# A change to a kernel

A Trainium2 kernel in raw Bass. Each change is traced through the code before it is run; then its result is given, and at the end why.

## The inputs

From the reference program:

~~~python
D_MODEL = 2048
BATCH = 1
SEQ = 512
DEPTH = 1
HEAD_DIM = 64
DIFF_HEADS = D_MODEL // 4 // (2 * HEAD_DIM)
FOX_HEADS = D_MODEL // 4 // HEAD_DIM
NSA_HEADS = D_MODEL // 2 // HEAD_DIM
NSA_GROUPS = 4
NSA_HPG = NSA_HEADS // NSA_GROUPS
CMP_BLOCK = 32
CMP_STRIDE = 16
CMP_HIDDEN = 256
SEL_BLOCK = 64
SEL_TOPK = 16
WINDOW = 512
QBLK = 128
NUM_BUCKETS = 32
MAX_DISTANCE = 128
N_GROUPS = 8
EXPERTS_PER_GROUP = 8
N_EXPERTS = N_GROUPS * EXPERTS_PER_GROUP
TOP_K_EXPERTS = 2
D_EXPERT = D_MODEL // 8
MOE_CHUNK = 128
RMS_EPS = 1e-6
NEG_INF = -1e30
SEL_FORCE = 1e4
D_IN = sum(SPLIT_SIZES)
D_MIX = DIFF_HEADS * 2 * HEAD_DIM + FOX_HEADS * HEAD_DIM + NSA_HEADS * HEAD_DIM
kernel_name = "hybrid_diff_fox_nsa_hmoe"
_drawn_inputs = setup_inputs
def setup_inputs(seed: int = 0) -> dict:
    key = jax.random.key(seed)
    ks = jax.random.split(key, 24)
    def nrm(k, shape, scale):
        return jax.random.normal(k, shape, jnp.float32) * scale
    return {
        "x": nrm(ks[0], (BATCH, SEQ, D_MODEL), 1.0),
        "ln1": 1.0 + nrm(ks[1], (DEPTH, D_MODEL), 0.02),
        "w_in": nrm(ks[2], (DEPTH, D_MODEL, D_IN), D_MODEL ** -0.5),
        "diff_lambda": nrm(ks[3], (DEPTH, 4, HEAD_DIM), 0.1),
        "diff_subln": 1.0 + nrm(ks[4], (DEPTH, 2 * HEAD_DIM), 0.02),
        "fox_bf": 1.0 + 3.0 * jax.random.uniform(ks[5], (DEPTH, FOX_HEADS), jnp.float32),
        "cmp_pos_k": nrm(ks[6], (DEPTH, CMP_BLOCK, HEAD_DIM), 0.1),
        "cmp_w1_k": nrm(ks[7], (DEPTH, CMP_BLOCK * HEAD_DIM, CMP_HIDDEN), (CMP_BLOCK * HEAD_DIM) ** -0.5),
        "cmp_w2_k": nrm(ks[8], (DEPTH, CMP_HIDDEN, HEAD_DIM), CMP_HIDDEN ** -0.5),
        "cmp_pos_v": nrm(ks[9], (DEPTH, CMP_BLOCK, HEAD_DIM), 0.1),
        "cmp_w1_v": nrm(ks[10], (DEPTH, CMP_BLOCK * HEAD_DIM, CMP_HIDDEN), (CMP_BLOCK * HEAD_DIM) ** -0.5),
        "cmp_w2_v": nrm(ks[11], (DEPTH, CMP_HIDDEN, HEAD_DIM), CMP_HIDDEN ** -0.5),
        "t5_table": nrm(ks[12], (NUM_BUCKETS, DIFF_HEADS + NSA_HEADS), 0.5),
        "w_out": nrm(ks[13], (DEPTH, D_MIX, D_MODEL), D_MIX ** -0.5),
        "ln2": 1.0 + nrm(ks[14], (DEPTH, D_MODEL), 0.02),
        "router_group_w": nrm(ks[15], (DEPTH, D_MODEL, N_GROUPS), D_MODEL ** -0.5),
        "router_group_b": nrm(ks[16], (DEPTH, N_GROUPS), 0.01),
        "router_expert_w": nrm(ks[17], (DEPTH, D_MODEL, N_EXPERTS), D_MODEL ** -0.5),
        "router_expert_b": nrm(ks[18], (DEPTH, N_EXPERTS), 0.01),
        "w_gate": nrm(ks[19], (DEPTH, N_EXPERTS, D_MODEL, D_EXPERT), D_MODEL ** -0.5),
        "w_up": nrm(ks[20], (DEPTH, N_EXPERTS, D_MODEL, D_EXPERT), D_MODEL ** -0.5),
        "w_down": nrm(ks[21], (DEPTH, N_EXPERTS, D_EXPERT, D_MODEL), D_EXPERT ** -0.5),
        "ln_f": 1.0 + nrm(ks[22], (D_MODEL,), 0.02),
    }
def setup_inputs(seed=0):
    import zlib
    import numpy as np
    out = dict(_drawn_inputs(seed))
    spreads = {}
    factors = {'diff_lambda': 8.0,
     'diff_subln': 13.616,
     'cmp_pos_k': 42.181,
     'router_group_b': 16.552,
     'router_expert_b': 27.818,
     'ln_f': 7.974,
     'cmp_w1_k': 2.998,
     'cmp_w2_k': 2.75,
     'cmp_pos_v': 4.65,
     'ln2': 5.193}
    for name, (base, spread) in spreads.items():
        noise = np.random.default_rng([zlib.crc32(name.encode()), seed]).standard_normal(out[name].shape)
        drawn = base * np.exp(spread * noise) if base else spread * noise
        out[name] = __import__('jax').numpy.asarray(drawn.astype(out[name].dtype))
    for name, factor in factors.items():
        out[name] = (out[name] * factor).astype(out[name].dtype)
    return out
~~~

## The kernel

This version passes the check below. Parts that the changes do not touch are left out, as marked.

~~~python
import math
from contextlib import ExitStack
import numpy as np
import concourse.bass as bass
from concourse import mybir
F32 = mybir.dt.float32
F32R = mybir.dt.float32r
BF16 = mybir.dt.bfloat16
I32 = mybir.dt.int32
U32 = mybir.dt.uint32
ALU = mybir.AluOpType
ACT = mybir.ActivationFunctionType
# ... lines 13 to 15 left out
T = 512
NT = T // P
KT = D // P
# ... lines 19 to 36 left out
D_EXPERT = D // 8
# ... lines 38 to 47 left out
CAP = 64
# ... lines 49 to 57 left out
C_RANK = C_IOTA + CAP
# ... lines 59 to 71 left out
ALL = [(g, kind, HEADS[g][1], pr, qb) for g in range(len(HEADS)) for kind, pr, qb in STEPS[HEADS[g][0]]]
START = [[step[0] for step in ALL].index(g) for g in range(len(HEADS))] + [len(ALL)]
FOX0, NSA0 = START[UNITS], START[2 * UNITS]
LOOK = 3
# ... lines 76 to 112 left out
def fillings():
    out = [([], []) for _ in range(len(ALL))]
    for g in range(len(HEADS) - 1):
        lo, hi = max(START[g] - LOOK, 0), START[g + 1] - LOOK
        slots = [(n, half) for n in range(lo, hi) for half in range(2 if len(STEPS[HEADS[g][0]]) == NT else 1)]
# ... lines 118 to 128 left out
        places, at = len(slots) - turns, 0
        for j, i in enumerate(tiles):
            parts = (j + 1) * places // len(tiles) - j * places // len(tiles)
            assert parts > 0
            for a in range(parts):
                n, half = slots[at]
                out[n][half].append((i, a * KT // parts, (a + 1) * KT // parts, False))
                at += 1
            if COLUMNS[i][1] == "v":
                n, half = slots[at]
                out[n][half].append((i, KT, KT, True))
                at += 1
        assert at == len(slots)
# ... lines 142 to 149 left out
def split_parts():
    places = [(n, half) for n in range(len(ALL)) for half in range(2)]
    begins, ends = {}, {}
    for z, (n, half) in enumerate(places):
        for tile, lo, hi, turns in FILL[n][half]:
            if lo == 0:
                begins[tile] = z
            if lo < hi == KT or turns:
                ends[tile] = z
    out = {place: [] for place in places}
    for i in range(SPLIT_V, ALL_TILES):
        window = [z for z in range(ends[i - 2] + (2 if COLUMNS[i - 2][1] == "k" else 1), begins[i]) if places[z][0] < NSA0 or places[z][1] == 1]
        window = window[:-1] if len(window) > 3 else window
        for part in range(4):
            out[places[window[part * len(window) // 4]]].append((i, part))
    return out
SPLIT_V = FIRST[9] + 1
SPLITS = split_parts()
OUT_V = ALL_TILES + NT + 1
for a in range(NT + 1):
    for part in range(4):
        step = OUT_FIRST - LOOK * 2 + part if a == 0 else OUT_FIRST + NT * (a - 1) + min(part, 2)
        SPLITS[step, 1].append((ALL_TILES + a, part))
PASSES = T // CAP
PER = PER_GROUP
SLOTS = 6
CHUNKS = 3 * E_ALL
ONCE = (SLOTS,)
# ... lines 178 to 184 stand in the diff
    return max((i for i in range(j) if turn[i] == turn[j]), default=None)
assert 2 * CAP == P and CHUNKS % SLOTS == 0 and PER % 2 == 0
LOAD_ORDER = [(0, 0), (0, 1)] + [load for e in range(1, E_ALL - 2) for load in ((e, 0), (e, 1), (e - 1, 2))]
LOAD_ORDER += [(E_ALL - 3, 2)] + [(e, kind) for e in range(E_ALL - 2, E_ALL) for kind in range(3)]
LOAD_PLACE = {load: n for n, load in enumerate(LOAD_ORDER)}
QUARTERED = ((9, 10), (11, 12))
def slot_of(n):
    return None if n in ONCE else n if n < SLOTS else (n - len(ONCE)) % FAST_SLOTS
def loads_before(n):
    return sum(signals_of(i) for i in range(n) if slot_of(i) == slot_of(n))
def signals_of(n):
    return 4 if any(n in pair for pair in QUARTERED) else 1
def user_before(n):
    return LOAD_ORDER[max(i for i in range(n) if slot_of(i) == slot_of(n))]
assert [user_before(n) for pair in QUARTERED for n in pair] == [(e, kind) for e in range(2) for kind in range(2)]
PIECES = (CHUNKS - 6, CHUNKS - 5, CHUNKS - 3, CHUNKS - 2)
SLOT_LOADS = [sum(signals_of(i) for i in range(CHUNKS - 1) if slot_of(i) == s and i not in PIECES) for s in range(FAST_SLOTS)]
assert [LOAD_ORDER[n] for n in PIECES] == [(e, kind) for e in range(E_ALL - 2, E_ALL) for kind in range(2)]
OUT_OF_RANGE = 4096
def constants():
# ... lines 205 to 228 left out
    c[:, C_IOTA:C_RANK] = np.arange(CAP)
    c[:, C_RANK:C_TOK] = rank
    c[:, C_TOK:C_ROWS] = t.T
    c[:, C_ROWS:] = np.where(rank < CAP, rank, -5000.0)
# ... lines 233 to 263 left out
def hybrid_block_moe_kernel(nc, x_in, ln1, w_in, diff_lambda, diff_subln, fox_bf, cmp_pos_k, cmp_w1_k,
# ... lines 265 to 267 left out
    with ExitStack() as ctx:
# ... lines 269 to 277 left out
        KB = 256
        X0, HT0, MIX0, RING0, AT0, END = 0, 32 * KB, 64 * KB, 96 * KB, 128 * KB, 188 * KB
        arena, rounded = {}, {}
        for name, a, b in (("x", X0, HT0), ("ht", HT0, MIX0), ("mix", MIX0, RING0), ("ring", RING0, AT0), ("at", AT0, END)):
# ... lines 282 to 284 left out
        def region(at, *shape, memory=arena):
            n = int(np.prod(shape))
            (a, whole), = [(a, t) for (a, b), t in memory.items() if a <= at and at + n <= b]
            flat = whole[:, at - a:at - a + n]
# ... lines 289 to 312 left out
        q_live = [[region(AT0 + at * KB, T) for at in (10, 16)], [region(AT0 + at * KB, T) for at in (20, 24)]]
        k_live = [[region(AT0 + at * KB, T) for at in (12, 18)], [region(AT0 + at * KB, T) for at in (22, 26)]]
        v_live = [region(AT0 + at * KB, NT, P) for at in (14, 28, 30)]
# ... lines 316 to 322 left out
        xT = region(HT0, 2, KT, HALF)
# ... lines 324 to 327 left out
        pick = region(RING0 + 28 * KB, PER * CAP)
# ... lines 329 to 348 left out
        at = [0]
        def tiny(*shape):
            n = int(np.prod(shape))
            a = small[:, at[0]:at[0] + n]
            at[0] += n
# ... lines 354 to 381 left out
        ln2_sb = tiny(KT)
# ... lines 383 to 406 left out
        row_hot = region(AT0, NT, P)
        slot_hot = region(AT0 + 2 * KB, 2, NT, CAP)
        y_low = region(AT0, 2, T, memory=rounded)
        spread = [region(AT0 + 4 * KB + KB // 2 + k * P, P, memory=rounded) for k in range(2)]
        logits = region(AT0 + 4 * KB + KB // 2, NT, N_GROUPS + E_ALL)
        tops = region(AT0 + 5 * KB + 3 * KB // 4, 2, NT, E_ALL)
        top1, top2 = tops[:, 0], tops[:, 1]
        marks = region(AT0 + 7 * KB + 3 * KB // 4, 2, NT, 2 * E_ALL)
        e_log = region(RING0 + 24 * KB, NT, E_ALL)
        cand = region(RING0 + 25 * KB, NT, E_ALL)
        cand2 = region(RING0 + 25 * KB, 2, NT, E_ALL)
        slots1 = region(RING0 + 27 * KB, NT, E_ALL)
        strip_sb = region(AT0 + 4 * KB, STRIP)
        negc_sb = region(AT0 + 6 * KB, T)
        banks = psum("banks", [P, 8, T])
        S = banks[:, 0:4, :].rearrange("p (a b) t -> p a b t", a=2)
        PT = banks[:, 4:6, :]
        O = banks[:, 6, :].rearrange("p (a b c) -> p a b c", a=2, b=2)
        PJ = banks[:, 7, :]
        acc = banks[:, 0:4, :]
        first_banks = (banks[:, 6, :], PJ, banks[:, 2, :], banks[:, 3, :])
        first_places = (banks[:, 6, :], banks[:, 2, :], banks[:, 3, :], banks[:, 0, :])
        RSTD = D_EXPERT + 2 * CAP
        whole_banks = (banks[:, 6, :], PJ, PT[:, 0, :], PT[:, 1, :])
        gu_bank = (PJ, banks[:, 6, :])
        def ends_all(c, g, e8):
            return isinstance(c, int) and isinstance(g, int) and (g, e8) == (N_GROUPS - 1, PER - 1)
        def in_pieces(c, g, e8):
            return isinstance(c, int) and isinstance(g, int) and g == N_GROUPS - 1 and e8 >= PER - 2
        def fast(c):
            return isinstance(c, int)
        def picks_ahead(c, g):
            return g * 2 * KT + (FIRST_MORE * KT if g else 0) if fast(c) else (c * N_GROUPS + g) * KT + N_GROUPS * KT + FIRST_MORE * KT
        def copies_ahead(c, g):
            return g * KT + (FIRST_MORE * KT // 2 if g else 0) if fast(c) else ((c * N_GROUPS + g) * (KT // 2) + N_GROUPS * KT // 2
                                                                               + FIRST_MORE * KT // 2)
        def half_after(g, h):
            return h * (KT // 2) + (FIRST_MORE * KT // 2 if h and not g else 0)
        def begins_all(c, g):
            return isinstance(c, int) and isinstance(g, int) and g == 0
        unit0 = {FIRST[0] + 1: S[:, 0, 0, :], FIRST[0] + 2: S[:, 1, 0, :]}
        lam_tmp = sb("lam_tmp", [P, 2, HD])
        g_tmp = sb("g_tmp", [P, 6, NT, N_GROUPS])
# ... lines 450 to 501 left out
        rstd_copied, own_slots, pick_ready, picked = (sem("rstd_copied"), sem("own_slots"),
                                                           sem("pick_ready"), sem("picked"))
        xT_a, xT_v = sem("xT_a"), sem("xT_v")
# ... lines 505 to 539 left out
        def _(sp):
            smalls = [
# ... lines 542 to 552 left out
                (ln2_sb, ln2[0].rearrange("(p k) -> p k", k=KT)),
            ]
            assert len(smalls) == N_SMALLS
            def load(n):
                if n >= RING:
                    sp.wait_ge(projected, n - RING + 1)
                at = 0
                for col, width in COLUMNS[n][2]:
                    sp.dma_start(ring[n % RING][:, :, at:at + width], w_cols[:, :, col:col + width])\
                      .then_inc(landed[n % RING], 16)
                    at += width
# ... lines 564 to 610 left out
            def load_quarters(pair):
                for k in range(4):
                    part = slice(k * KT // 4 * D_EXPERT, (k + 1) * KT // 4 * D_EXPERT)
                    for n in pair:
# ... lines 615 to 621 left out
                        sp.dma_start(chunk[s][:, part], sources[kind][:, e, part]).then_inc(ex_in[s], 16)
# ... lines 623 to 672 left out
            def load_pieces(pair):
                for k in range(4):
                    part = slice(k * KT // 4 * D_EXPERT, (k + 1) * KT // 4 * D_EXPERT)
                    for n in pair:
# ... lines 677 to 679 left out
                        sp.dma_start(chunk[slot_of(n)][:, part], sources[kind][:, e, part]).then_inc(piece_in[e - E_ALL + 2][k], 16)
# ... lines 681 to 702 left out
            with sp.If(most > CAP):
# ... lines 704 to 713 left out
        def _(pool):
# ... lines 715 to 725 left out
            def gather(c, g, i, b):
# ... lines 727 to 729 left out
                if begins_all(c, g):
# ... lines 731 to 734 left out
                if begins_all(c, g):
# ... lines 736 to 762 left out
            with pool.If(most > CAP):
# ... lines 764 to 768 left out
        def _(pe):
            mm = nc.tensor.matmul
# ... lines 771 to 783 left out
            def project_half(tokens, lo, hi):
                for k in range(lo, hi):
                    for i, (w, h) in enumerate(((w_high[0], hT_high), (w_low[0], hT_high), (w_high[0], hT_low))):
                        ins = mm(PJ[0:MISC, tokens], w[:, k, 0:MISC], h[:, k, tokens],
# ... lines 788 to 800 left out
            def project(n, out, lo, hi, width=P):
                if lo == 0 and n < SPLIT_V:
                    pe.wait_ge(w_split, n + 1)
                elif lo == 0:
                    pe.wait_ge(w_split_v, n - SPLIT_V + 1)
                high, low = w_high[n % 2], w_low[n % RING]
                for k in range(lo, hi):
                    for i, (w, h) in enumerate(((high, hT_high), (low, hT_high), (high, hT_low))):
                        ins = mm(out, w[:, k, 0:width], h[:, k, :], start=k == 0 and i == 0, stop=k == KT - 1 and i == 2)
                if hi == KT:
                    ins.then_inc(projected, 1)
            def project_unit(n, lo, hi):
                if lo == 0:
# ... lines 814 to 816 left out
                project(n, PJ[:], lo, hi)
# ... lines 818 to 827 left out
            mm(Oflat[0:T5_HEADS, 0:STRIP], tab_sb[:], consts[0:BUCKETS + 1, C_BUCKET:C_BUCKET + STRIP],
# ... lines 829 to 840 left out
            for t in range(NT):
                for i in range(t + 1):
                    ins = mm(PT[:, 0, t * FOX_HEADS:(t + 1) * FOX_HEADS], tri[:, 3 * P:4 * P] if i == t else ones,
# ... lines 844 to 848 left out
            for a in range(4):
                kv, half = a // 2, a % 2
                for k in range(KT):
                    ins = mm(H[:, a, :], w1[kv][:, k, half * P:(half + 1) * P],
# ... lines 853 to 861 left out
            for half in range(2):
                ins = mm(Oflat[:, 0:GROUPS * N_CMP], w2k_sb[:, half, :, :].rearrange("p a d -> p (a d)"),
                         gl_h[:, 0, half, :], start=half == 0, stop=half == 1)
            for g in range(GROUPS):
                for half in range(2):
                    ins = mm(Oflat[0:N_CMP, P + g * HD:P + (g + 1) * HD], gl_h[:, 1, half, g * N_CMP:(g + 1) * N_CMP],
# ... lines 868 to 871 left out
            def scores(n):
# ... lines 873 to 879 left out
                for half in range(2):
                    rows = slice(half * HD, (half + 1) * HD)
                    cols = slice(qb * P, (qb + 1) * P)
                    if kind == "cmp":
                        for p2 in range(2):
                            ins = mm(S[:, par, half, p2 * CMP_PAD:(p2 + 1) * CMP_PAD], q[p2][rows, cols],
                                     kcT[rows, u, :], start=True, stop=True)
                    elif kind != "both":
                        W = (qb + 1) * P
                        ins = mm(S[:, par, half, 0:W], q[pr][rows, cols], keys[kind == "win"][rows, 0:W],
                                 start=True, stop=True)
                if kind == "both":
                    W = (qb + 1) * P
                    for win in range(2):
                        for half in range(2):
                            rows = slice(half * HD, (half + 1) * HD)
                            ins = mm(S[:, par, half, win * W:(win + 1) * W], q[pr][rows, cols], keys[win][rows, 0:W],
# ... lines 897 to 912 left out
            def values(n):
# ... lines 914 to 923 left out
                if kind == "diff":
                    for kb in range(qb + 1):
                        ins = mm(O[:, par, 0, :], pT[:, 0, kb * P:(kb + 1) * P], v[:, kb, :],
                                 start=kb == 0, stop=kb == qb)
                else:
                    if kind in ("slc", "both"):
                        mm(O[:, pr, 0, :], vblk[:, u, pr * P:(pr + 1) * P], cmp_pT, start=True, stop=False)
                    blocks = [(part, kb) for part in (("slc", "win") if kind == "both" else (kind,)) for kb in range(qb + 1)]
                    for j, (part, kb) in enumerate(blocks):
                        for half in range(2):
                            rows = slice(half * HD, (half + 1) * HD)
                            cols = {"fox": rows, "slc": slice(0, HD), "win": slice(HD, P)}[part]
                            o = O[rows, par if kind == "fox" else pr, 0, :]
                            ins = mm(o, v[:, kb, cols], pT[:, half, j * P:(j + 1) * P],
                                     start=kind == "fox" and kb == 0, stop=part != "slc" and kb == qb)
                ins.then_inc(outs_ready, 1)
            def fill(n, half):
                for tile, lo, hi, turns in filling(n, half):
                    if lo < hi:
                        project_unit(tile, lo, hi)
# ... lines 944 to 948 left out
            def out_products(out, n, t, first, last):
                c, (w_hi, w_lo) = OUT_LIST[n - ALL_TILES][1], piece(n)
                for i in range(4):
                    for k, (a, b) in enumerate(((mixT_high_r, w_hi), (mixT_high_r, w_lo), (mixT_low_r, w_hi))):
                        ins = mm(out, a[:, 4 * c + i, t * P:(t + 1) * P], b[:, i, :],
# ... lines 954 to 974 left out
            for n in range(ALL_STEPS):
# ... lines 976 to 978 left out
                filled = any(lo < hi for _, lo, hi, _ in filling(n, 0))
# ... lines 980 to 1030 left out
            def add_logits(t):
                pe.wait_ge(x2_copied, 4 * t + 4)
                for k in range(KT):
                    ins = mm(PJ[:, t * R:(t + 1) * R], hT[:, k, t * P:(t + 1) * P], rw_sb[:, k, :],
# ... lines 1035 to 1042 left out
            def place_rows(c):
                pe.wait_ge(row_hot_ready, c + 1)
                fence(c)
                for t in range(NT):
                    ins = mm(acc[:, 2, 0:2 * N_GROUPS], row_hot[:, t, :], placed[:, t, :], start=t == 0, stop=t == NT - 1)
                ins.then_inc(rows_ready2, 1)
            def place_slots(c):
                pe.wait_ge(slots1_ready, c + 1)
                fence(c)
                for t in range(NT):
                    ins = mm(acc[:, 0, 0:E_ALL], row_hot[:, t, :], slots1[:, t, :], start=t == 0, stop=t == NT - 1)
                ins.then_inc(slots_ready, 1)
            def place_marks(c):
                pe.wait_ge(marks_ready, c + 1)
                fence(c)
                for j in range(2 * NT):
                    for side in range(2):
                        ins = mm(acc[side * CAP:(side + 1) * CAP, 1, 0:2 * E_ALL], slot_hot[:, j // NT, j % NT, :],
                                 marks[:, j // NT, j % NT, :], start=j == 0, stop=j == 2 * NT - 1)
                ins.then_inc(spread_ready, 1)
            def keep_busy(n):
                for k in range(n):
                    mm(Oflat[:, 0:P], hT[:, k % (KT // 2), 0:P], ident, start=True, stop=True)
            keep_busy(8)
            pe.wait_ge(group_ready, 1)
            for t in range(NT):
                for i in range(t + 1):
                    ins = mm(acc[:, 3, t * N_GROUPS:(t + 1) * N_GROUPS], before_b[:] if i == t else ones_b[:],
                             group_hot[:, i, :], start=i == 0, stop=i == t)
            for i in range(NT):
                ins = mm(acc[:, 3, NT * N_GROUPS:(NT + 1) * N_GROUPS], ones_b[:], group_hot[:, i, :],
# ... lines 1074 to 1076 left out
            place_rows(0)
            keep_busy(11)
            pe.wait_ge(chosen_ready, 1)
            for t in range(NT):
                for i in range(t + 1):
                    ins = mm(PT[:, 1, t * E_ALL:(t + 1) * E_ALL], before_b[:] if i == t else ones_b[:],
                             chosen[:, i, :], start=i == 0, stop=i == t)
            for i in range(NT):
                ins = mm(PT[:, 0, 0:E_ALL], ones_b[:], chosen[:, i, :], start=i == 0, stop=i == NT - 1)
            ins.then_inc(ranks_ready, 1)
            keep_busy(4)
            place_slots(0)
            keep_busy(6)
            first_rows = xg[0].rearrange("r (p k) -> r k p", k=KT)
            def pick_first(part, j):
                lo, hi = FIRST_PARTS[part]
                if j == 0:
                    pe.wait_ge(first_picks, part + 1)
                if part == 0 and j == 0:
                    pe.wait_ge(idx_ready, 1)
                    pe.wait_ge(xg_in[0], 16)
                at = part * KT + j - len(first_places)
                if at >= 0:
                    pe.wait_ge(xT_v if at % 2 else xT_a, at // 2 + 1)
                mm(first_places[j % 4][:, 0:hi - lo], first_rows[:, j, :], pick[:, lo:hi], start=True, stop=True).then_inc(picked, 1)
            def pick_half(g, h):
                pe.wait_ge(pick_ready, g + 1)
                rows = xg[g % 2].rearrange("r (p k) -> r k p", k=KT)
                if not h:
                    pe.wait_ge(xg_in[g % 2], g // 2 * 16 + 16)
                for j in range(KT):
                    if j == TURN4.index(0):
                        pe.wait_ge(hid_done, g * PER + PER // 2 * h)
                    if j == TURN4.index(2):
                        pe.wait_ge(y_v, 2 * (g * PER + PER // 2 * h - 1) - 1)
                    if j == TURN4.index(3):
                        pe.wait_ge(y_v, 2 * (g * PER + PER // 2 * h - 1))
                    i = last_user(TURN4, j)
                    if i is not None:
                        pe.wait_ge(xT_v if i % 2 else xT_a, copies_ahead(0, g) + half_after(g, h) + i // 2 + 1)
                    slots = pick[:, h * HALF:(h + 1) * HALF]
                    mm(whole_banks[TURN4[j]][:, 0:HALF], rows[:, j, :], slots, start=True, stop=True).then_inc(picked, 1)
            def pick_rows(c, g, i, b, first):
                done = c * N_GROUPS + g
                place = first_banks if first else whole_banks
                pe.wait_ge(pick_ready, done + 1)
# ... lines 1123 to 1126 left out
                for j in range(KT):
# ... lines 1128 to 1131 left out
                    at = last_user(TURN4, j)
                    if at is not None:
                        pe.wait_ge(xT_v if at % 2 else xT_a, copies_ahead(c, g) + (at // 2 + 1))
                    fence(c, g)
                    mm(place[TURN4[j]], rows[:, j, :], pick, start=True, stop=True).then_inc(picked, 1)
            def chunk_landed(c, g, e8, kind):
                slot = (3 * e8 + kind) % SLOTS
                before = (c - 1) * (CHUNKS // SLOTS) + g * (3 * PER // SLOTS) + (SLOT_LOADS[slot] + (3 * e8 + kind) // SLOTS)
                if isinstance(c, int):
                    n = LOAD_PLACE[g * PER + e8, kind]
                    if n in ONCE:
                        pe.wait_ge(once_in, 32)
                        return [part[:, k * D_EXPERT:(k + 1) * D_EXPERT] for part in second_gate for k in range(KT // 2)]
# ... lines 1145 to 1150 left out
            def spread_result(c, g, e8):
# ... lines 1152 to 1155 left out
                for m in range(2):
                    pe.wait_ge(y_v, e * 2 + (m + 1))
                    fence(c, g)
                    for part in (y_high, y_low):
                        for side in range(2):
                            rows = slice(side * CAP, (side + 1) * CAP)
                            ins = mm(acc[:, 2 * m + side, :], spread[e8 % 2][rows, :], part[rows, m, :],
                                     start=e8 == 0 and part is y_high, stop=e8 == PER - 1 and part is y_low)
# ... lines 1164 to 1166 left out
            def gate_up(c, g, e8):
# ... lines 1168 to 1174 left out
                if begins_all(c, g) and any(e8 * CAP == lo for lo, _ in FIRST_PARTS[1:]):
                    picks, done = -1, KT // 2
                if e8 == 0 and not fast(c):
                    pe.wait_ge(xT_a, done + 8)
                    pe.wait_ge(xT_v, done + 8)
                if picks is not None and (g or e8 >= PER // 2):
                    i = max(j for j in range(KT) if TURN4[j] == 1)
                    pe.wait_ge(xT_v if i % 2 else xT_a, done + i // 2 + 1)
                fence(c, g)
                def root_of_slots():
                    for i in range(PER):
                        ins = mm(place[0:CAP, RSTD + i * N_GROUPS:RSTD + (i + 1) * N_GROUPS], pick[:, i * CAP:(i + 1) * CAP],
                                 row_rstd, start=True, stop=True)
                    return ins
                if e8 == 0 and not begins_all(c, g):
                    root_of_slots()
                for j in range(KT):
                    if picks is not None:
                        pe.wait_ge(xT_v if j % 2 else xT_a, done + j // 2 + 1)
                    if j % 4 == 0 and in_pieces(c, g, e8):
                        pe.wait_ge(piece_in[e8 - PER + 2][j // 4], 32)
                    if begins_all(c, g) and e8 == 0 and j + len(first_places) < KT:
                        pick_first(0, j + len(first_places))
                    x = xT[:, 0 if fast(c) else e8 // 4, j, e8 % 4 * CAP:(e8 % 4 + 1) * CAP]
                    mm(place[0:CAP, 0:D_EXPERT], x, gate[j], start=j == 0, stop=j == KT - 1)
                    ins = mm(place[CAP:2 * CAP, 0:D_EXPERT], x, up[j], start=j == 0, stop=j == KT - 1)
                    if begins_all(c, g) and e8 < len(QUARTERED) and j % 4 == 3 and j < KT - 1:
                        ins.then_inc(quarter_used, 1)
                if e8 == 0 and begins_all(c, g):
                    pe.wait_ge(pick_ready, 1)
                    ins = root_of_slots()
                ins.then_inc(gu_done, 1)
            def turn_hidden(c, g, e8):
                pe.wait_ge(hid_done, c * E_ALL + g * PER + e8 + 1)
                fence(c, g)
                for j in range(2):
                    ins = nc.tensor.transpose(gu_bank[e8 % 2][:, D_EXPERT + j * CAP:D_EXPERT + (j + 1) * CAP],
                                              hid[0:CAP, j:D_EXPERT:2], ident[0:CAP, 0:CAP])
                ins.then_inc(hid_transposed, 1)
            def down_product(c, g, e8):
                e = c * E_ALL + g * PER + e8
                down = chunk_landed(c, g, e8, 2)
                pe.wait_ge(hidT_done, e + 1)
                pe.wait_ge(y_v, e * 2)
                fence(c, g)
                for m in range(2):
                    if ends_all(c, g, e8):
                        pe.wait_ge(tail_in[m], 16)
                    for j in range(2):
                        for side in range(2):
                            ins = mm(PT[side * CAP:(side + 1) * CAP, m, :], hidT[:, j, :],
# ... lines 1226 to 1238 left out
            def group(c, g, i, b, begins, final):
                for e8 in range(PER):
                    if in_pieces(c, g, e8):
                        finish_expert(c, g, e8 - 1, begins)
                        gate_up(c, g, e8)
                        continue
                    gate_up(c, g, e8)
                    if begins_all(c, g) and e8 == 0:
                        for part in range(1, len(FIRST_PARTS)):
                            for j in range(KT):
                                pick_first(part, j)
                        place_marks(c)
                    if e8:
                        finish_expert(c, g, e8 - 1, begins)
                    elif not begins:
                        finish_expert(c, g - 1, PER - 1, False)
                    if e8 == PER // 2 - 1 and fast(c):
                        pick_half(g, 1)
                if final:
                    finish_expert(c, g, PER - 1, begins)
                    spread_result(c, g, PER - 1)
                elif fast(c):
                    pick_half(g + 1, 0)
                else:
                    pick_rows(c, g + 1, i + b, 1 - b, False)
            for j in range(len(first_places)):
                pick_first(0, j)
            for g in range(N_GROUPS):
                group(0, g, g // 2, g % 2, g == 0, g == N_GROUPS - 1)
            pe.wait_ge(most_ready, 1)
            most = pe.value_load(most_i[0:1, 0:1], min_val=0, max_val=T)
            with pe.If(most > CAP):
                with pe.Fori(1, PASSES + 1) as c:
                    place_rows(c)
                    place_slots(c)
                    place_marks(c)
                    pick_rows(c, 0, 0, 0, True)
                    group(c, 0, 0, 0, True, False)
                    group(c, 1, 0, 1, False, False)
                    with pe.Fori(1, N_GROUPS // 2 - 1) as i:
                        for b in range(2):
                            group(c, i * 2 + b, i, b, False, False)
                    group(c, N_GROUPS - 2, N_GROUPS // 2 - 1, 0, False, False)
                    group(c, N_GROUPS - 1, N_GROUPS // 2 - 1, 1, False, True)
            with pe.Else():
                pe.wait_ge(most_ready, 1)
        @block.scalar
        def _(act):
# ... lines 1287 to 1291 left out
            def round_tile(n):
# ... lines 1293 to 1296 left out
                fn(w_high[n % 2][:, :, 0:width], ring[n % RING][:, :, 0:width], ACT.Copy).then_inc(w_rounded, 1)
# ... lines 1298 to 1300 left out
            def round_rows(t):
                for j in range(4):
                    g = 4 * t + j
                    act.wait_ge(hT_transposed, g + 1)
                    fn(hT_high[:, 4 * j:4 * j + 4, t * P:(t + 1) * P],
                       S[:, g // 2 % 2, g % 2, :].rearrange("p (a b) -> p a b", a=4), ACT.Copy).then_inc(hT_rounded, 1)
# ... lines 1307 to 1323 left out
            def take_out(n):
                g, name, _ = COLUMNS[n]
                if name == "misc":
                    act.wait_ge(projected, n + 1)
                    fn(turning[0:MISC, :], PJ[0:MISC, :], ACT.Copy).then_inc(staged_a, 1)
# ... lines 1329 to 1333 left out
                if name == "v":
                    fn(turning, PJ[:], ACT.Copy).then_inc(staged_a, 1)
# ... lines 1336 to 1338 left out
                if name == "k":
                    for half in range(2):
                        ins = fn(k_live[g % 2][0][half * HD:(half + 1) * HD, :], PJ[0:HD, :], ACT.Copy)
                else:
                    ins = fn(q_live[g % 2][name == "q1"], unit0.get(n, PJ[:]), ACT.Copy, scale=SIGN[kind] * SCALE)
                ins.then_inc(staged_a, 1)
            def take_turned(n):
# ... lines 1346 to 1349 left out
                fn(v_live[g % 3].rearrange("p t n -> p (t n)"), PJ[:], ACT.Copy).then_inc(staged_a, 1)
# ... lines 1351 to 1355 left out
            fn(strip_sb[0:T5_HEADS, :], Oflat[0:T5_HEADS, 0:STRIP], ACT.Copy, scale=-1.0).then_inc(strip_copied, 1)
            def copy_kv(j):
                act.wait_ge(projected, 2 + j)
                for e in range(2):
                    ins = fn(kv2[0:HD, 2 * j + e, :], S[e * HD:(e + 1) * HD, j // 2, j % 2, :], ACT.Copy)
# ... lines 1361 to 1364 left out
            fn(fg[:].rearrange("p t n -> p (t n)"), PJ[:, 0:NT * MISC], ACT.Copy).then_inc(staged_a, 1)
            act.wait_ge(staged_a, 2)
            fn(gates, fg[:, :, FOX_HEADS:], ACT.Exp, scale=-1.0).then_inc(g_exp, 1)
# ... lines 1368 to 1371 left out
            fn(fz[:, 1], fz[:, 1], ACT.Exp, scale=-1.0).then_inc(f_exp, 1)
# ... lines 1373 to 1383 left out
            fn(negc_sb[0:FOX_HEADS, :], PT[0:FOX_HEADS, 1, :], ACT.Copy, scale=-1.0).then_inc(cum_copied_a, 1)
            act.wait_ge(gelu_in, 1)
            fn(gl_a, gl_a, ACT.Tanh, scale=math.sqrt(2 / math.pi)).then_inc(gelu_tanh, 1)
            act.wait_ge(projected, K0 + 1)
            round_after(K0)
            def exps(n):
# ... lines 1390 to 1394 left out
                if kind == "cmp":
                    ins = fn(probs[:, par, 0, 0:P].rearrange("p (h n) -> p h n", h=2), S[:, par, :, 0:2 * CMP_PAD],
                             ACT.Exp, scale=-1.0)
                elif kind == "both":
                    W = (qb + 1) * P
                    for half in range(2):
                        for win in range(2):
                            keys = slice(win * W, (win + 1) * W)
                            ins = fn(probs[:, par, half, keys], S[:, par, half, keys], ACT.Exp,
                                     bias=nmx_both[:, par, half, win:win + 1], scale=SIGN[kind],
                                     accum_out=rsum_both[:, par, half, win:win + 1])
                else:
                    for half in range(2):
                        ins = fn(probs[:, par, half, 0:(qb + 1) * P], S[:, par, half, 0:(qb + 1) * P], ACT.Exp,
                                 bias=nmx[:, par, half:half + 1], scale=SIGN[kind], accum_out=rsum[:, par, half:half + 1])
                ins.then_inc(exp_done, 1)
            def copy_pT(n):
# ... lines 1412 to 1416 left out
                fn(cmp_pT if kind == "cmp" else pT[:, 0, 0:w], PT[:, 0, 0:w], ACT.Copy).then_inc(pT_copied_a, 1)
# ... lines 1418 to 1422 left out
            def take_outs(n, half):
                for tile, lo, hi, _ in filling(n, half):
                    if lo < hi == KT:
# ... lines 1426 to 1432 left out
            def turn_next(n):
                return n < ALL_STEPS and any(turns and lo == KT for _, lo, _, turns in filling(n, 0))
            def out_copy(n):
# ... lines 1436 to 1440 left out
                if kind == "diff":
                    ins = fn(diff_rows[:, qb, u * P:(u + 1) * P], O[:, n % 2, 0, :], ACT.Copy)
                elif kind == "fox":
                    ins = fn(mixT[:, UNITS + u, cols], O[:, n % 2, 0, :], ACT.Copy)
                else:
                    ins = fn(mixT[:, 2 * UNITS + 2 * u + pr, cols], O[:, pr, 0, :], ACT.Copy)
                ins.then_inc(out_done, 1)
            def round_mix(c, t):
                act.wait_ge(out_done, OUTS[START[4 * c] if c < 3 else ALL_STEPS])
                cols = slice(t * P, (t + 1) * P)
                fn(mixT_high_r[:, 4 * c:4 * c + 4, cols], mixT[:, 4 * c:4 * c + 4, cols], ACT.Copy).then_inc(mix_high, 1)
# ... lines 1452 to 1481 left out
            for u, bank in enumerate((PT[:, 0, :], PT[:, 1, :], PJ[:], Oflat)):
                act.wait_ge(diff_turned, u + 1)
                fn(mixT_high_r[:, u, :], bank, ACT.Copy).then_inc(diff_high, 1)
# ... lines 1485 to 1487 left out
            def turn_copy(g):
                t, j = divmod(g, 4)
                act.wait_ge(x2_transposed, g + 1)
                fn(hT[:, 4 * j:4 * j + 4, t * P:(t + 1) * P], turn_banks[j].rearrange("p (a b) -> p a b", a=4), ACT.Copy)\
# ... lines 1492 to 1505 left out
            for g in range(4, 4 * NT):
                turn_copy(g)
                if g == 4 + NT:
                    for t in range(NT):
                        root(ss[:, t:t + 1], NT + 2 + t)
            act.wait_ge(g_max, 1)
            fn(g_tmp[:, 1], g_tmp[:, 0], ACT.Exp).then_inc(g_exped, 1)
            def copy_picked(c, g, first):
                place = first_banks if first else whole_banks
                for j in range(0, KT, 2):
                    act.wait_ge(picked, picks_ahead(c, g) + (j + 1))
                    fn(xT[:, :, j, :], place[TURN4[j]].rearrange("p (h s) -> p h s", h=2), ACT.Copy, scale=ln2_sb[:, j:j + 1])\
                        .then_inc(xT_a, 1)
            def copy_half(g, h):
                for j in range(0, KT, 2):
                    act.wait_ge(picked, picks_ahead(0, g) + 2 * half_after(g, h) + j + 1)
                    fn(xT[:, 0, j, :], whole_banks[TURN4[j]][:, 0:HALF], ACT.Copy, scale=ln2_sb[:, j:j + 1]).then_inc(xT_a, 1)
            def copy_first(part):
                lo, hi = FIRST_PARTS[part]
                for j in range(0, KT, 2):
                    act.wait_ge(picked, part * KT + j + 1)
                    fn(xT[:, 0, j, lo:hi], first_places[j % 4][:, 0:hi - lo], ACT.Copy, scale=ln2_sb[:, j:j + 1]).then_inc(xT_a, 1)
            def square_rows(c, g, b):
                done = c * N_GROUPS + g
                for n, q in enumerate(BANK_ORDER):
                    act.wait_ge(acc_added, done * NT + (n + 1))
                    if not fast(c) or done or n:
                        act.wait_ge(acc_squared, done * NT + n)
                    fn(acc[:, q, :], xg[b][:, q * T:(q + 1) * T], ACT.Square, accum_out=ss4[:, q:q + 1]).then_inc(acc_squared, 1)
                act.wait_ge(f_ms, done + 1)
                fn(fms, fms, ACT.Sqrt).then_inc(f_root, 1)
            def gate(c, g, e8):
                e = c * E_ALL + g * PER + e8
                place = gu_bank[e8 % 2]
                act.wait_ge(gu_done, e + 1)
                act.wait_ge(hid_done, e)
                if e8 == 0:
                    fn(rstd_of_slot[0:CAP, :], place[0:CAP, RSTD:RSTD + PER * N_GROUPS], ACT.Copy).then_inc(rstd_copied, 1)
                    act.wait_ge(rstd_copied, c * N_GROUPS + g + 1)
                fn(silu[0:CAP, :], place[0:CAP, 0:D_EXPERT], ACT.Silu,
                   scale=rstd_of_slot[0:CAP, bass.ds(e8 * N_GROUPS + g, 1)]).then_inc(silu_done, 1)
                if ends_all(c, g, e8):
                    fn(warm, ident[:, 0:1], ACT.Sqrt)
            def take_result(c, g, e8):
                e = c * E_ALL + g * PER + e8
                act.wait_ge(spread_built, e + 1)
                for m, done in enumerate((half_down, down_done)):
                    act.wait_ge(done, e + 1)
                    fn(y_high[:, m, :], PT[:, m, :], ACT.Copy, scale=own_weight[e8 % 2]).then_inc(y_a, 1)
# ... lines 1555 to 1578 left out
            for part in range(len(FIRST_PARTS)):
                copy_first(part)
# ... lines 1581 to 1584 left out
            with act.If(most > CAP):
# ... lines 1586 to 1597 left out
        def _(dve):
# ... lines 1599 to 1784 left out
            def split_quarters(n, half):
                for tile, part in SPLITS[n, half]:
                    if part == 0:
                        dve.wait_ge(w_rounded, tile + 1)
                    ks = slice(4 * part, 4 * part + 4)
                    ins = v.tensor_tensor(w_low[tile % RING][:, ks, :], ring[tile % RING][:, ks, :],
                                          w_high[tile % 2][:, ks, :].bitcast(F32), ALU.subtract)
                    if part == 3:
# ... lines 1793 to 1800 left out
            def after_fill(n, half):
                for tile, lo, hi, turns in filling(n, half):
                    if lo < hi == KT:
# ... lines 1804 to 1821 left out
            for n in range(ALL_STEPS):
                ends_k = any(COLUMNS[tile][1] == "k" and lo < hi == KT for tile, lo, hi, _ in filling(n, 0))
# ... lines 1824 to 1863 left out
            for m in range(NT):
                if m == NT - 2:
                    dve.wait_ge(rw_in, 32)
                    v.tensor_tensor(rw_sb, rw_sb, bcast(ln2_sb, 2, N_GROUPS + E_ALL), ALU.mult).then_inc(rw_ready, 1)
# ... lines 1868 to 1926 left out
            def build_pick(c, g):
# ... lines 1928 to 1930 left out
                v.tensor_tensor(pick.rearrange("p (e s) -> p e s", e=PER), bcast(iota, 1, PER), bcast(group_slots, 2, CAP),
# ... lines 1932 to 1938 left out
            pick_by_slots = pick.rearrange("p (e s) -> p e s", e=PER)
            for lo, hi in FIRST_PARTS:
                es = slice(lo // CAP, hi // CAP)
                v.tensor_tensor(pick_by_slots[:, es, :], bcast(iota, 1, es.stop - es.start),
                                bcast(group_slots[:, es], 2, CAP), ALU.is_equal).then_inc(first_picks, 1)
            es = slice(HALF // CAP, PER)
            v.tensor_tensor(pick_by_slots[:, es, :], bcast(iota, 1, PER - es.start), bcast(group_slots[:, es], 2, CAP),
                            ALU.is_equal).then_inc(pick_ready, 1)
            def copy_picked(c, g, first):
                place = first_banks if first else whole_banks
                for j in range(1, KT, 2):
                    dve.wait_ge(picked, picks_ahead(c, g) + (j + 1))
                    v.tensor_scalar(xT[:, :, j, :], place[TURN4[j]].rearrange("p (h s) -> p h s", h=2), ln2_sb[:, j:j + 1], None,
                                    ALU.mult).then_inc(xT_v, 1)
            def copy_half(g, h):
                for j in range(1, KT, 2):
                    dve.wait_ge(picked, picks_ahead(0, g) + 2 * half_after(g, h) + j + 1)
                    v.tensor_scalar(xT[:, 0, j, :], whole_banks[TURN4[j]][:, 0:HALF], ln2_sb[:, j:j + 1], None, ALU.mult)\
                        .then_inc(xT_v, 1)
            def copy_first(part):
                lo, hi = FIRST_PARTS[part]
                for j in range(1, KT, 2):
                    dve.wait_ge(picked, part * KT + j + 1)
                    v.tensor_scalar(xT[:, 0, j, lo:hi], first_places[j % 4][:, 0:hi - lo], ln2_sb[:, j:j + 1], None, ALU.mult)\
                        .then_inc(xT_v, 1)
            copy_first(0)
            link(v.tensor_tensor(cand2, tops, bcast(ranks, 1, 2), ALU.mult))
            link(v.tensor_reduce(rank_f[:], cand2, AX_X, ALU.add))
            v.tensor_tensor(slot_hot, bcast(bcast(iota, 1, NT), 1, 2), bcast(rank_f[:], 3, CAP), ALU.is_equal)
            dve.wait_ge(g_exped, 1)
            link(v.tensor_reduce(g_sum, g_tmp[:, 1], AX_X, ALU.add))
            dve.wait_ge(e_exped, 1)
            link(v.tensor_scalar(one_e, ex, 1.0, None, ALU.add))
            link(v.tensor_tensor(one_e, one_e, g_sum, ALU.mult))
            link(v.reciprocal(wts[:, 0, :], one_e))
            link(v.tensor_tensor(wts[:, 0, :], wts[:, 0, :], rstd, ALU.mult))
            link(v.tensor_tensor(wts[:, 1, :], wts[:, 0, :], ex, ALU.mult))
            link(v.tensor_scalar(rowv1, grank, 1.0, None, ALU.add))
            v.tensor_tensor(marks[:, :, :, E_ALL:], tops, bcast(wts, 3, E_ALL), ALU.mult)
            v.tensor_tensor(marks[:, :, :, 0:E_ALL], tops, bcast(bcast(rowv1, 2, E_ALL), 1, 2), ALU.mult)\
                .then_inc(marks_ready, 1)
            link(v.tensor_reduce(p_g[:, 0:1], PT[:, 0, 0:E_ALL], AX_X, ALU.max))
            link(v.scalar_tensor_tensor(p_g[:, 0:1], p_g[:, 1:2], -float(P - CAP), p_g[:, 0:1], ALU.add, ALU.max))
            v.tensor_copy(most_i[:], p_g[:, 0:1]).then_inc(most_ready, 1)
            def take_marks(c):
                dve.wait_ge(spread_ready, c + 1)
# ... lines 1985 to 2000 left out
            def build_spread(c, g, e8):
                at = bass.ds(g * PER + e8, 1)
                v.tensor_copy(own_weight[e8 % 2], weight_of_slot[:, at])
                v.tensor_scalar(spread[e8 % 2], row_iota, row_of_slot[:, at], None, ALU.is_equal).then_inc(spread_built, 1)
            def hidden(c, g, e8):
# ... lines 2006 to 2008 left out
                v.tensor_tensor(hid[0:CAP, :], silu[0:CAP, :], gu_bank[e8 % 2][CAP:2 * CAP, 0:D_EXPERT], ALU.mult)\
                    .then_inc(hid_done, 1)
            def copy_hidT(c, g, e8):
                dve.wait_ge(hid_transposed, c * E_ALL + g * PER + e8 + 1)
                v.tensor_copy(hidT, gu_bank[e8 % 2][:, D_EXPERT:D_EXPERT + 2 * CAP].rearrange("p (a b) -> p a b", a=2))\
# ... lines 2014 to 2020 left out
            def last_norm(c, g, b):
# ... lines 2022 to 2024 left out
                if begins_all(c, g):
# ... lines 2026 to 2028 left out
            def group(c, g, i, b, final, begins):
                for e8 in range(PER):
                    before = None if e8 == 0 and begins else (c, g, e8 - 1) if e8 else (c, g - 1, PER - 1)
                    if begins_all(c, g) and e8 == 0:
                        for part in range(1, len(FIRST_PARTS)):
                            copy_first(part)
# ... lines 2035 to 2073 left out
            with dve.If(most > CAP):
                link(v.tensor_scalar(rowv, grank, float(CAP), None, ALU.add))
                with dve.Fori(1, PASSES + 1) as c:
                    link.loop(c - 1, 5)
                    link(v.tensor_scalar(rowv, rowv, -float(CAP), None, ALU.add))
# ... lines 2079 to 2081 left out
                    v.tensor_tensor(slot_hot, bcast(bcast(iota, 1, NT), 1, 2), bcast(bcast(rowv, 2, CAP), 1, 2), ALU.is_equal)
# ... lines 2083 to 2119 left out
~~~

## The check

Each version is built for the chip and then run in the instruction-level simulator with its race detector on. The run must end, and the outputs must be finite and agree with the reference within bounds. A version can fail by a data race, a semaphore race, a deadlock, NaN or inf, wrong values, a read of memory that it has not written, or a refusal by the build. The simulator fills memory that was never written with NaN and refuses most reads of bytes that still belong to an earlier tile.

## Change 1, to the kernel above

~~~diff
--- before.py
+++ after.py
@@ -178,7 +178,7 @@
 FAST_SLOTS = SLOTS + 2
 HALF = PER // 2 * CAP
 BANK_ORDER = (0, 1, 2, 3)
-FIRST_PARTS = ((0, HALF),)
+FIRST_PARTS = ((0, 2 * CAP), (2 * CAP, HALF))
 FIRST_MORE = len(FIRST_PARTS) - 1
 TURN4 = (0, 1, 2, 3) * 3 + (0, 2, 3, 0)
 def last_user(turn, j):
~~~

### Trace

1. The diff has one hunk. `FIRST_PARTS` goes from one range (0, 256) to (0, 128) and (128, 256), since CAP = 64 and HALF = PER // 2 * CAP = 256 with PER = 8. `FIRST_MORE` goes from 0 to 1. This touches `first_picks`, `picked`, `xT_a`, `xT_v`, the columns of `pick` and `xT`, and the banks of `first_places` (6, 2, 3, 0). It also changes the offsets in `picks_ahead`, `copies_ahead` and `half_after`.

2. Do the counts still agree? KT = 16. Two parts give 32 picks, 16 `xT_a` and 16 `xT_v`. For g = 0, h = 1, `half_after` = 8 + 8 = 16, so `copy_half` waits `picked` ≥ 32 + j + 1. That second half makes 48 picks and 24 copies per engine. For g = 1, `picks_ahead` = 32 + 16 = 48 and `copies_ahead` = 16 + 8 = 24. At c = 1, g = 0 the picks are 128 + 128 + 16 = 272, and the fast pass makes 8·32 + 16 = 272. Copies come to 64 + 64 + 8 = 136 on each engine, which also agrees.

3. Are the pick columns and xT written before use? DVE builds both parts with `.then_inc(first_picks, 1)`, and `pick_first` waits `part + 1` at j = 0. Experts 0 and 1 read xT columns 0..127, from part 0. At e8 = 2, `e8 * CAP == lo` is 128 == 128, so `picks, done = -1, KT // 2`. Its loop waits 8 + j // 2 + 1, up to 16 on both counters. Expert 3 follows on the same queue. No read precedes its copy.

4. Can the new part deadlock? PE runs `pick_first(1, j)` after `gate_up(0, 0, 0)` and before `place_marks`. ACT runs `copy_first` for both parts in a row. DVE runs `copy_first(1)` at the head of `group`, after its `marks_ready` work, which waits on none of these picks. The call of `take_marks` is in lines left out; placed after `copy_first(1)` it matches PE's order. The printed lines form no cycle.

5. Reuse of the banks inside the picks: `at = part * KT + j - 4`. Pick (1, 0) has at = 12 and waits `xT_a` ≥ 7, the copy of part 0's j = 12 from bank 6. Pick (1, 4) has at = 16, `xT_a` ≥ 9. Pick (1, 12) has at = 24, `xT_a` ≥ 13, and writes bank 6 again. Pick (1, 14) has at = 26, `xT_a` ≥ 14. Pick (1, 15) has at = 27, `xT_v` ≥ 14. Each overwrite among the picks is ordered.

6. Who next writes bank 6? `gu_bank = (PJ, banks[:, 6, :])`, so `gate_up(0, 0, 1)` writes bank 6. Before the change, gate 0 waited at j = 12 for part 0's copy from that bank. Now the last bank 6 pick is (1, 12). Its reader is ACT's `fn(xT[:, 0, j, lo:hi], first_places[j % 4]...)`, whose completion makes `xT_a` 15.

7. What makes PE wait for `xT_a` ≥ 15? The picks end at 14. `place_marks(0)` waits `marks_ready`, incremented by DVE before `copy_first(1)`, and writes bank 1. In `group`, `gate_up` precedes `finish_expert(c, g, e8 - 1, begins)`, so no wait for expert 0's hidden result intervenes there. In `gate_up` at g = 0, e8 = 1, the guard `(g or e8 >= PER // 2)` is false; the assignment to `picks` fires only at e8 = 2. The first wait that reaches 15 is expert 2's at j = 12, too late. The opening lines of `gate_up` are left out; no printed line closes the gap.

8. PE's `mm(place[0:CAP, 0:D_EXPERT], ...)` therefore starts on bank 6, partitions 0..63, with ACT's read of bank 6 on all partitions unordered. The Trainium skill's PSUM page says two engines on one bank × quadrant at once raise `PSUM_COLLISION`, with no arbitration. The marks matmuls between give time but no order.

9. Banks 2, 3 and 0 of part 1 are next written by `spread_result`, behind `y_v`. ACT's `gate` follows `copy_first` on its strict FIFO queue, and expert 0's hidden and down products follow that. Expert 2's waits also cover them for later work. No second fault shows.

10. Counts, columns and other banks hold. The unclosed access is ACT's read of part 1, j = 12, in bank 6 against expert 1's gate products. The forecast is a data race on that PSUM bank; the doubt is an unseen wait at the head of `gate_up`.

Verdict before the run: it fails with a data race (chance of passing: 27 in 100).

### Result

The version failed with a data race.

~~~text
PsumBankConflict: PSUM bank conflict (core 0): PE WRITE(banks) and the earlier Activation READ(banks) both use PSUM bank 6, partitions 0-31, and nothing orders them: the earlier instruction is Activation instruction #590 and engine PE is only synchronized with Activation instructions through #589.
Prior Instruction I-17172 : ACT Activation wait:S[picked]>=29 out=[dt.float32@ht_region_set+3200:[[8192, 128], [1, 128]]] in=[dt.float32@banks_set+3072:[[4096, 128], [1, 128]], 0, dt.float32@small_set+597:[[896, 128], [1, 1]], 0] func=ActivationFunctionType.Copy  update:S[xT_a]++1
Current Instruction I-6869 :  PE Matmult wait:S[ex_in3]>=16 out=[dt.float32@banks_set+3072:[[4096, 64], [1, 256]]] in=[dt.float32@at_region_set+11264:[[15360, 128], [1, 256]], dt.float32@ht_region_set+64:[[8192, 128], [1, 64]]] start_tensor_calc=True stop_tensor_calc=False tile_size=(128, 64) tile_position=(0, 0) 
~~~

## Trying a fix

Steps 6 to 8 found this fault. `picked` >= 29 with `xT_a` is ACT's copy of part 1, j = 12, from bank 6; PE's Matmult is expert 1's first gate product. A repair must make PE wait for `xT_a` >= 15 before expert 1.

~~~diff
--- before.py
+++ after.py
@@ -1175,4 +1175,7 @@
                 if begins_all(c, g) and any(e8 * CAP == lo for lo, _ in FIRST_PARTS[1:]):
                     picks, done = -1, KT // 2
+                if begins_all(c, g) and e8 == 1:
+                    last = max(j for j in range(KT) if j % len(first_places) == 0)
+                    pe.wait_ge(xT_a, FIRST_MORE * (KT // 2) + last // 2 + 1)
                 if e8 == 0 and not fast(c):
                     pe.wait_ge(xT_a, done + 8)
~~~

`last` is 12, so the wait asks for 8 + 6 + 1 = 15, exactly the copy of part 1 that last reads bank 6, and it covers both the gate and the up products of expert 1. ACT's copies need only picks that PE has already issued, so no cycle arises, and no count changes. The remaining risk is a left-out wait or count, such as one around `pick` or `xg`, that still assumes one part; the printed offsets make this unlikely. Chance of passing: 86 in 100.

The patched version passed the check.

The run confirms that the wait closes the reported pair and that no second fault shows; the patched version was not run on a chip. The patch cures the fault and keeps both parts. Expert 1's products give up only the overlap with that one copy, since the picks already waited for `xT_a` ≥ 14; the copy of j = 14, from bank 3, may still run beside them. "A repair must make PE wait" is too strong: the added picks could also be given other banks, if the accesses to those banks are ordered too. The same wait could stand in `group` after `place_marks(0)`.

## Why change 1 failed

The deciding rule is on the Trainium skill's PSUM page: two engines on one bank × quadrant need an order between them. Before the change that order came from expert 0's own loop, as step 6 recounts, which awaited the only part's last copy from bank 6. The page says an overlap raises `PSUM_COLLISION` and mostly corrupts the read, so a run on a chip can end in that error or in wrong values when they overlap; none was made.

The trace in hindsight. The forecast was right. Steps 6 to 8 decided it, and the message shows exactly the pair that they named. The counts of step 2 and the waits of step 5 hold when recounted. Step 7 rested partly on the left-out head of `gate_up`; the result settles that nothing there orders the pair. Step 4 left the place of `take_marks` open; the message does not settle it, but the patched version ran to the end, so its place causes no deadlock there. No second fault was named, and none showed.

To carry over. When a rotation of PSUM banks gains another round, find the last reader of each bank and check that the next writer outside the rotation is ordered after that read, by a wait for its count or through a chain of other waits; the rotation's own waits stop short of its last copies.
